# A change to a kernel

A Trainium2 kernel in raw Bass. Each change is traced through the code before it is run; then its result is given, and at the end why.

## The inputs

From the reference program:

~~~python
D_MODEL = 1024
BATCH = 1
SEQ = 1024
DEPTH = 1
MIX_WIDTH = D_MODEL // 2
HG_KEY_DIM = 128
HG_HEADS = MIX_WIDTH // HG_KEY_DIM
HG_VAL_DIM = MIX_WIDTH // HG_HEADS
HG_KEY_WIDTH = HG_HEADS * HG_KEY_DIM
HG_WIDTH = HG_HEADS * HG_VAL_DIM
HG_CHUNK = 64
DIFF_HEAD_DIM = 64
DIFF_HEADS = MIX_WIDTH // (2 * DIFF_HEAD_DIM)
DIFF_QK_WIDTH = DIFF_HEADS * 2 * DIFF_HEAD_DIM
DIFF_V_WIDTH = DIFF_HEADS * 2 * DIFF_HEAD_DIM
Q_BLOCK = 128
IN_WIDTH = 2 * HG_KEY_WIDTH + 2 * HG_WIDTH + 2 * DIFF_QK_WIDTH + 2 * DIFF_V_WIDTH + 2 * D_MODEL
RMS_EPS = 1e-6
kernel_name = "hybrid_hgrn2_diffattn_gated_block"
_drawn_inputs = setup_inputs
def setup_inputs(seed: int = 0) -> dict:
    key = jax.random.key(seed)
    ks = jax.random.split(key, 20)
    f32 = jnp.float32
    n = lambda k, shape, s: jax.random.normal(k, shape, f32) * s
    return {
        "x": n(ks[0], (BATCH, SEQ, D_MODEL), 1.0),
        "c": n(ks[1], (BATCH, D_MODEL), 1.0),
        "w_ada": n(ks[2], (DEPTH, D_MODEL, 3 * D_MODEL), D_MODEL ** -0.5),
        "b_ada": n(ks[3], (DEPTH, 3 * D_MODEL), 0.01),
        "g_pre": 1.0 + n(ks[4], (DEPTH, D_MODEL), 0.02),
        "g_post": 1.0 + n(ks[5], (DEPTH, D_MODEL), 0.02),
        "w_in": n(ks[6], (DEPTH, D_MODEL, IN_WIDTH), D_MODEL ** -0.5),
        "lb_logits": n(ks[7], (DEPTH + 1, HG_KEY_WIDTH), 0.5),
        "hg_norm_gain": 1.0 + n(ks[8], (DEPTH, HG_WIDTH), 0.02),
        "lambda_q1": n(ks[9], (DEPTH, DIFF_HEAD_DIM), 0.1),
        "lambda_k1": n(ks[10], (DEPTH, DIFF_HEAD_DIM), 0.1),
        "lambda_q2": n(ks[11], (DEPTH, DIFF_HEAD_DIM), 0.1),
        "lambda_k2": n(ks[12], (DEPTH, DIFF_HEAD_DIM), 0.1),
        "diff_norm_gain": 1.0 + n(ks[13], (DEPTH, DIFF_V_WIDTH), 0.02),
        "w_branch_a": n(ks[14], (DEPTH, HG_WIDTH, D_MODEL), HG_WIDTH ** -0.5),
        "w_branch_b": n(ks[15], (DEPTH, DIFF_V_WIDTH, D_MODEL), DIFF_V_WIDTH ** -0.5),
        "w_out": n(ks[16], (DEPTH, D_MODEL, D_MODEL), D_MODEL ** -0.5),
    }
def setup_inputs(seed=0):
    import zlib
    import numpy as np
    out = dict(_drawn_inputs(seed))
    spreads = {}
    factors = {'b_ada': 3.826,
     'g_pre': 3.243,
     'g_post': 13.595,
     'hg_norm_gain': 31.342,
     'lambda_q1': 27.691,
     'lambda_k1': 41.558,
     'lambda_k2': 37.352,
     'diff_norm_gain': 38.007,
     'lambda_q2': 8.0}
    for name, (base, spread) in spreads.items():
        noise = np.random.default_rng([zlib.crc32(name.encode()), seed]).standard_normal(out[name].shape)
        drawn = base * np.exp(spread * noise) if base else spread * noise
        out[name] = __import__('jax').numpy.asarray(drawn.astype(out[name].dtype))
    for name, factor in factors.items():
        out[name] = (out[name] * factor).astype(out[name].dtype)
    return out
~~~

## The kernel

This version passes the check below. Parts that the changes do not touch are left out, as marked.

~~~python
from contextlib import ExitStack
import numpy as np
import concourse.bass as bass
from concourse import mybir
ALU = mybir.AluOpType
ACT = mybir.ActivationFunctionType
AX_X = mybir.AxisListType.X
F32 = mybir.dt.float32
F32R = mybir.dt.float32r
I32 = mybir.dt.int32
P = 128
D = 1024
S = 1024
KT = D // P
NT = S // P
HALF = 512
HEADS = 4
# ... lines 18 to 32 left out
GROUPS = 4 * (HEADS + 2)
# ... lines 34 to 41 left out
def tile_of(g, j):
    r, pair = divmod(g, 4)
    if r < HEADS:
        return PAIRS[pair][j], r
    return ("ma" if r == HEADS else "mb"), 2 * pair + j
# ... lines 47 to 65 left out
ROUND_SLOTS = 2 * ROUND
ROWS = [7, 6, 5, 4, 3, 2, 1, 0]
QK_AT = [2, 7, 12, 17, 22, 27, 32, 36]
EXP_AT = [4, 9, 14, 19, 24, 29, 34, 37]
COMB_AT = [6, 11, 16, 21, 26, 31, 35, 39]
# ... lines 71 to 83 stand in the diff
SUM_LOW_AT = {17: M6, 21: M5, 26: M7, 30: M4}
EVICT_AT = {19: (2, 0), 23: (2, 1), 27: (3, 0), 29: (3, 1)}
SECOND = [2, 3, 4, 7, 0, 1, 5, 6]
PIECES = [(0, 2), (2, 4), (4, 8)]
def units(m):
    out = []
    for h in range(HEADS):
        s = m - ROUND_SLOTS * (h + 1)
        for name, at in (("dvt", DVT_AT), ("ssb", SSB_AT)):
            out += [(name, h, z) for z in range(2) if s == at[z]]
        for p, i in enumerate(ROWS):
            if s == PV_AT[p]:
                out.append(("pv", h, i))
            if s == QK_AT[p]:
                out.append(("qk", h, i))
            out += [("tr", h, 2 * i + half) for half, at in enumerate(TR_AT[p]) if s == at]
    for h in range(HEADS):
        s = m - ROUND_SLOTS * h
        if s in LEV_AT:
            out.append(("lev", h, LEV_AT.index(s)))
        for name, at in (("vt", VT_AT), ("kt", KT_AT), ("st", ST_AT), ("o", O_AT), ("ssa", SSA_AT)):
            out += [(name, h, z) for z in range(2) if s == at[z]]
    return out
def attention(m, at):
    return [(h, z) for h in range(HEADS) for z in range(len(at)) if m == ROUND_SLOTS * (h + 1) + at[z]]
def recurrence(m, at, first=None):
    return [(h, z) for h in range(HEADS) for z in range(len(at))
            if m == ROUND_SLOTS * h + (first if first and h == 0 else at)[z]]
ORDER = [u for m in range(SLOTS) for u in units(m)]
AT = {u: n for n, u in enumerate(ORDER)}
BANK_Y = {"ssa": "act", "pv": "act", "kt": "act", "o": "act", "lev": "dve", "st": "dve"}
BANK_X = {"tr": "act", "vt": "act", "dvt": "act", "ssb": "act"}
# ... lines 116 to 120 left out
    return before(u, [k for k, e in BANK_Y.items() if e == "act"])
def y_dve(u):
    return before(u, [k for k, e in BANK_Y.items() if e == "dve"])
# ... lines 124 to 131 left out
def build(nc, x, c, w_ada, b_ada, g_pre, g_post, w_in, lb_logits, hg_norm_gain, lambda_q1, lambda_k1,
          lambda_q2, lambda_k2, diff_norm_gain, w_branch_a, w_branch_b, w_out, out):
    ctx = ExitStack()
    with ctx:
        BLOCK = 4096
        START = SCRATCH + 128
        def block_at(name, at, n=1, dt=F32, shape=None):
            return nc.alloc_sbuf_tensor_at(name, shape or [P, int(n * 1024)], dt, offset=START + int(at * BLOCK))
# ... lines 140 to 155 left out
        snap_b = block_at("snap_b", 35.5, 0.5)
        q = block_at("q", 36)
        k = block_at("k", 37)
        f = block_at("f", 38)
# ... lines 160 to 165 stand in the diff
        gate_a = block_at("gate_a", 42)
        stage = block_at("stage", 43)
        dq = block_at("dq", 44)
        dk = block_at("dk", 45)
        va_tok = block_at("va_tok", 46)
        p0 = [block_at(f"p0_{n}", 47 + n) for n in range(2)]
        p1 = block_at("p1", 49)
        at = block_at("at", 50)
        gate_b = block_at("gate_b", 51)
# ... lines 175 to 180 stand in the diff
        acc_g = block_at("acc_g", 53)
        Y_AT = [36, 38, 40, 41, 43, 37, 39, 42]
        y = [block_at(f"y{m}", Y_AT[m]) for m in range(KT)]
        y_all = block_at("y_all", 44, 8)
        sb = [y_all[:, m * S:(m + 1) * S] for m in range(KT)]
        o_raw = [[block_at(f"o_raw{b}{h}", (0, 12)[b] + h) for h in range(HEADS)] for b in range(2)]
# ... lines 187 to 203 left out
        def small(name, n, dt=F32):
            t = nc.alloc_sbuf_tensor_at(name, [P, n], dt, offset=small_at[0])
            small_at[0] += 4 * ((n + 7) // 8 * 8)
            return t
# ... lines 208 to 213 stand in the diff
        def col(n):
            used[0] += n
            return cols[:, used[0] - n:used[0]]
        c_col, b_mod, b_gate = col(KT), col(2 * KT), col(KT)
        pre_col, post_col = col(KT), col(KT)
        gain_a, gain_b, lb_raw = col(HEADS), col(HEADS), col(2 * HEADS)
# ... lines 220 to 225 left out
        lb_diff, lb, one_less_lb = col(HEADS), col(HEADS), col(HEADS)
# ... lines 227 to 232 left out
        o_dram = [nc.dram_tensor(f"o_kept{b}", [HEADS, P, S], F32).ap() for b in "ab"]
        pj = [ctx.enter_context(nc.psum_tensor(f"pj{n}", [P, HALF], F32)) for n in range(2)]
        sp = ctx.enter_context(nc.psum_tensor("sp", [P, 2, 1024], F32))
        bx = ctx.enter_context(nc.psum_tensor("bx", [P, HALF], F32))
        by = ctx.enter_context(nc.psum_tensor("by", [P, HALF], F32))
        def sem(name):
            return ctx.enter_context(nc.semaphore(name))
# ... lines 240 to 245 left out
        s_const = sem("s_const")
        s_sigc = sem("s_sigc")
# ... lines 248 to 279 left out
        s_unit = {n: sem("s_u_" + n) for n in ("ssa", "pv", "tr", "ssb", "vt", "lev", "kt", "dvt", "st", "o", "br", "qk")}
# ... lines 281 to 283 left out
        s_max = sem("s_max")
        s_nm = sem("s_nm")
        s_exp = sem("s_exp")
        s_comb = sem("s_comb")
        s_upd = sem("s_upd")
# ... lines 289 to 294 stand in the diff
        s_obh = sem("s_obh")
        s_kept = [sem(f"s_kept{b}") for b in "ab"]
        s_or = [sem(f"s_or{b}") for b in "ab"]
        s_ohi = [sem(f"s_ohi{b}") for b in "ab"]
        s_olo = [sem(f"s_olo{b}") for b in "ab"]
# ... lines 300 to 322 left out
        nc_ok = nc.allow_non_contiguous_dma(reason="columns of small vectors")
        ctx.enter_context(nc_ok)
        block = ctx.enter_context(nc.Block())
        mod_bank = sp[:, 1, HALF:2 * HALF]
        br_banks = [by, bx, sp[:, 1, 0:HALF], sp[:, 1, HALF:2 * HALF]]
        first_banks = [[by[:, :], bx[:, :]], [pj[0][:, :], pj[1][:, :]],
                       [sp[:, 0, 0:HALF], sp[:, 0, HALF:2 * HALF]], [sp[:, 1, 0:HALF], mod_bank]]
        XT_BANKS = [0, 1, 2, 3, 4, 5, 6, 0, 4, 5, 6, 4, 5, 6, 4, 5]
        xt_bank = [[first_banks[j][th] for th in range(2) for j in range(4)][n] for n in XT_BANKS]
        def part(t, n):
            return t[:, n * HALF:(n + 1) * HALF]
# ... lines 334 to 339 left out
            v = y_all[:, :].rearrange("p (k n) -> p k n", k=KT)
            return v[:, 4 * kh:4 * kh + 4, (t + 4 * j) * P:(t + 4 * j + 1) * P]
        def in_four(t):
            return t.rearrange("p (k n) -> p k n", k=4)
        def y_free(eng, e):
# ... lines 345 to 351 stand in the diff
        @block.sync
        def _(sp_):
            def load_w(g):
                for m in range(4):
                    j, kh = divmod(m, 2)
# ... lines 357 to 360 left out
            def load_wb(m):
# ... lines 362 to 367 left out
                sp_.dma_start(wb_raw[m % 2][:, :].rearrange("p (k n) -> p k n", k=HEADS),
# ... lines 369 to 390 left out
            for g in range(2, GROUPS):
# ... lines 392 to 403 left out
                if pair == 3 and 1 <= r <= HEADS:
                    sp_.wait_ge(s_oah, 2 * r)
                    sp_.dma_start(o_dram[0][r - 1], oa[:, :]).then_inc(s_kept[0], 16)
                if pair == 1 and 2 <= r <= HEADS + 1:
                    sp_.wait_ge(s_obh, 2 * (r - 1))
                    sp_.dma_start(o_dram[1][r - 2], ob[:, :]).then_inc(s_kept[1], 16)
            for b in range(2):
                sp_.wait_ge(s_kept[b], 16 * HEADS)
# ... lines 412 to 415 left out
            for h in range(HEADS):
                sp_.dma_start(o_raw[0][h][:, :], o_dram[0][h]).then_inc(s_or[0], 16)
            sp_.wait_ge(s_proj, use(STEPS - PROD + M5) + 1)
            for h in range(HEADS):
                sp_.dma_start(o_raw[1][h][:, :], o_dram[1][h]).then_inc(s_or[1], 16)
            def load_wo(n, dst, kh, nh):
                src = w_out[0, kh * HALF:(kh + 1) * HALF, nh * HALF:(nh + 1) * HALF].rearrange("(k p) n -> p k n", p=P)
# ... lines 423 to 426 left out
            sp_.wait_ge(s_olo[0], HEADS)
            load_wo(0, b_raw[M1], 0, 0)
            for m in range(2, 2 * KT):
# ... lines 430 to 436 left out
                if m == 10:
                    sp_.wait_ge(s_unit["br"], 16)
# ... lines 439 to 450 left out
            sp_.dma_start(out_v[(NT - 1) * P:NT * P, HALF:D], part(last, 1)).then_inc(s_out[1], 16)
            sp_.wait_ge(s_fin, NT + 1)
            sp_.dma_start(out_v[(NT - 1) * P:NT * P, 0:HALF], part(last, 0)).then_inc(s_out[1], 16)
# ... lines 454 to 456 left out
        N_CONST = 10 + 2 + 6 + 6
        @block.gpsimd
        def _(pool):
            def select(view, pattern, base, mult, fill, op=ALU.is_ge):
                pool.affine_select(out=view, in_=view, compare_op=op, fill=fill, base=base,
                                   pattern=pattern, channel_multiplier=mult).then_inc(s_const, 1)
                done[0] += 1
            done = [0]
            for t, v in [(ident, 0.0), (causal, 0.0), (ones, 1.0)] + [(m, 1.0) for m in masks] + [(sc, 0.0)]:
                pool.memset(t[:, :], v).then_inc(s_const, 1)
                done[0] += 1
            pool.wait_ge(s_const, done[0])
# ... lines 469 to 472 left out
            pool.wait_ge(s_const, done[0])
# ... lines 474 to 487 left out
            def low(v, g, raw):
# ... lines 489 to 492 left out
                pool.tensor_tensor(w_lo[slot(v)][:, :], raw[:, :], w_hi[slot(v)][:, :].bitcast(F32),
                                   ALU.subtract).then_inc(s_wlo, 1)
# ... lines 495 to 498 left out
            def first_sum(g):
                for e in (0, 2):
                    pool.wait_ge(s_wq[g % 2][e], 16 * (g // 2 + 1))
                combine(w_raw[g % 2][2], w_raw[g % 2][0], w_raw[g % 2][2], ALU.subtract)
            def weights(g, m):
# ... lines 504 to 513 left out
                elif m == M6:
# ... lines 515 to 517 left out
                    combine(a12, a12, a22, ALU.subtract)
                    ring_free(v)
                    combine(s2, a22, a21, ALU.subtract)
# ... lines 521 to 540 left out
            def wb_low(m):
                z = m % 2
                if m < 2:
                    pool.wait_ge(s_kept[0], 16 * HEADS)
                pool.wait_ge(s_wbhi, m + 1)
                pool.tensor_tensor(wb_lo[z][:, :], wb_raw[z][:, :], wb_hi[z][:, :].bitcast(F32),
                                   ALU.subtract).then_inc(s_wblo, 1)
# ... lines 548 to 554 left out
            def low_y(v, raw):
                ring_free(v)
                pool.wait_ge(s_whj, act_highs(v) + 1)
                pool.tensor_tensor(in_four(w_lo[slot(v)][:, :]), raw, in_four(w_hi[slot(v)][:, :].bitcast(F32)),
                                   ALU.subtract).then_inc(s_wlo, 1)
            s2 = in_four(y_sum[:, :])
            for t in range(PAIRS_OUT):
# ... lines 562 to 566 left out
                if t == 0:
                    pool.wait_ge(s_ysum, 2 * KT)
                    combine_y(a12, a12, a22, ALU.subtract)
                    low_y(v + M6, s2)
                else:
# ... lines 572 to 574 left out
                    combine_y(a12, a12, a22, ALU.subtract)
# ... lines 576 to 581 left out
        def _(pe):
            def unit(u):
# ... lines 584 to 592 left out
                if name == "qk":
# ... lines 594 to 599 left out
                    for c0 in range(0, w, HALF):
                        c1_ = min(c0 + HALF, w)
                        for m in range(2):
# ... lines 603 to 605 left out
                            if c1_ == w:
                                last.then_inc(s_unit["qk"], 1)
                    return
                if name == "tr":
                    i, half = divmod(n, 2)
                    pe.wait_ge(s_comb, row_no(h, i) + 1)
                    for kk in range(4 * half, min(i + 1, 4 * half + 4)):
                        last = pe.transpose(bx[:, (kk % 4) * P:(kk % 4 + 1) * P], p0[i % 2][:, kk * P:(kk + 1) * P],
                                            ident[:, :])
                elif name == "pv":
                    i = n
                    pe.wait_ge(s_xa, x_act(("tr", h, 2 * i + (i >= 4))) + 1)
                    for kk in range(i + 1):
                        last = pe.matmul(by[:, 0:P], va_tok[:, kk * P:(kk + 1) * P], at[:, kk * P:(kk + 1) * P],
                                         start=(kk == 0), stop=(kk == i))
                elif name in ("vt", "dvt"):
# ... lines 622 to 625 left out
                    for kk in range(4):
                        cc = 4 * n + kk
                        last = pe.transpose(bx[:, kk * P:(kk + 1) * P], stage[:, cc * P:(cc + 1) * P], ident[:, :])
                elif name == "lev":
# ... lines 630 to 636 left out
                    for cc in range(NT):
                        for z in range(2):
                            zs = slice(cc * P + 64 * z, cc * P + 64 * z + 64)
                            zp = slice(64 * z, 64 * z + 64)
                            if n == 0:
                                last = pe.matmul(by[zp, cc * 64:(cc + 1) * 64], k[:, zs], q[:, zs], start=True, stop=True)
                            elif n < 7:
                                qv = q[:, zs].rearrange("p (b s j) -> p b s j", s=2, j=LEVELS[n - 1])[:, :, 1, :]
                                last = pe.matmul(by[zp, cc * 32:(cc + 1) * 32], k[:, zs], qv, start=True, stop=True)
                            elif z == 0:
                                last = pe.matmul(by[zp, cc * 64:(cc + 1) * 64], k[:, zs],
                                                 q[:, cc * P + 64:(cc + 1) * P], start=True, stop=True)
                elif name == "kt":
                    pe.wait_ge(s_upd, 8 * h + 8)
                    for kk in range(4):
                        cc = 4 * n + kk
                        last = pe.transpose(by[:, kk * P:(kk + 1) * P], k[:, cc * P:(cc + 1) * P], ident[:, :])
                elif name == "st":
                    pe.wait_ge(s_ya, y_act(("kt", h, n)) + 1)
                    for cc in range(4 * n, min(4 * n + 4, NT - 1)):
                        cs = slice(cc * P, (cc + 1) * P)
                        last = pe.matmul(by[:, (cc % 4) * P:(cc % 4 + 1) * P], kt[:, cs], v_tok[:, cs], start=True, stop=True)
                elif name == "o":
                    pe.wait_ge(s_yd, y_dve(("st", h, 1)) + 1)
                    for cc in range(4 * n, 4 * n + 4):
                        cs = slice(cc * P, (cc + 1) * P)
                        dst = by[:, (cc % 4) * P:(cc % 4 + 1) * P]
                        last = pe.matmul(dst, v_tok[:, cs], sc[:, cs], start=True, stop=(cc == 0))
# ... lines 665 to 675 stand in the diff
            pe.transpose(mod_bank[:, 0:VECS], vec_rows[0:VECS, :], ident[0:VECS, 0:VECS]).then_inc(s_vect, 1)
            def x_block(n):
                half, kk = divmod(n, KT)
                if n == 0:
# ... lines 680 to 690 left out
            def mod_columns(p):
# ... lines 692 to 695 left out
                for z in range(2):
                    for e in range(a, b):
                        c0 = 2 * P * a + z * P * (b - a) + P * (e - a)
                        last = pe.matmul(mod_bank[:, KT * z + e:KT * z + e + 1], acc[:, c0:c0 + P], ones[:, 0:1],
# ... lines 700 to 712 left out
            pe.wait_ge(s_const, N_CONST)
# ... lines 714 to 716 left out
            for _ in range(2):
                pe.matmul(first_banks[3][0], ident[:, :], sc[:, 0:HALF], start=True, stop=True)
# ... lines 719 to 782 left out
            for m in range(4 * PROD, SLOTS):
                if m == 53:
                    pe.wait_ge(s_agd, KT)
                    for e in range(KT):
                        last = pe.matmul(bx[:, e:e + 1], acc_g[:, e * P:(e + 1) * P], ones[:, 0:1], start=True, stop=True)
# ... lines 788 to 793 left out
            def branch(n):
# ... lines 795 to 803 left out
                elif n < 4:
                    pe.wait_ge(s_exp, 2 * NT * HEADS)
# ... lines 806 to 808 left out
                for h in range(HEADS):
                    pe.wait_ge(s_olo[b], h + 1)
                    hs = slice(h * P, (h + 1) * P)
                    os_ = slice(h * S + half * HALF, h * S + (half + 1) * HALF)
                    pe.matmul(bank[:, :], wb_hi[z][:, hs], o_hi[b][:, os_], start=(h == 0), stop=False)
                    pe.matmul(bank[:, :], wb_hi[z][:, hs], o_lo[b][:, os_], start=False, stop=False)
                    last = pe.matmul(bank[:, :], wb_lo[z][:, hs], o_hi[b][:, os_], start=False, stop=(h == HEADS - 1))
                last.then_inc(s_unit["br"], 1)
# ... lines 817 to 829 left out
        def _(act):
# ... lines 831 to 845 left out
            def scale_x(t):
                x_t = x_in[:, t * D:(t + 1) * D]
                act.activation(x_t, x_t, ACT.Copy, scale=r_x[:, t:t + 1]).then_inc(s_xnb, 1)
            def x_out(n):
                half, kk = divmod(n, KT)
                act.wait_ge(s_xtr, n + 1)
                act.activation(part(xq[kk // 4][half], kk % 4), xt_bank[n], ACT.Copy).then_inc(s_xt, 1)
# ... lines 853 to 859 left out
            def block_high(e):
                kh, th, kk = e // 8, e // 4 % 2, e % 4
                act.wait_ge(s_b, e + 1)
                act.activation(part(b_hi[HI_OF[kh][th]], kk), part(xq[kh][th], kk), ACT.Copy).then_inc(s_bh, 1)
# ... lines 864 to 866 left out
                    affine(e)
                    block_high(e - 1)
                block_high(e1 - 1)
            square(0)
# ... lines 871 to 876 stand in the diff
            square(2)
            square(3)
            root(0)
            for t in range(4, NT):
# ... lines 881 to 905 left out
            def first_out(j, th):
# ... lines 907 to 910 left out
                act.activation(part((f, q, stage, gate_a)[j], th), first_banks[j][th], ACT.Copy).then_inc(s_pja, 1)
            def sum_high(m, raw):
                act.activation(b_hi[m][:, :], raw[:, :], ACT.Copy).then_inc(s_bhi[m], 1)
            def event(n):
# ... lines 915 to 920 left out
                if m == M1:
                    if g > 2:
                        act.wait_ge(s_pjd, dve_reads(n - PROD + M7 - M1))
                    act.activation(snap_a[:, :], bank[:, :], ACT.Copy).then_inc(s_pja, 1)
                elif m == M6:
                    if g > 2:
                        act.wait_ge(s_pjd, dve_reads(n - PROD + M3 - M6))
                    act.activation(snap_b[:, :], bank[:, :], ACT.Copy).then_inc(s_pja, 1)
                elif m == M5:
                    act.wait_ge(s_pjd, dve_reads(n + M2 - M5))
                    act.activation(snap_a[:, :], bank[:, :], ACT.Copy).then_inc(s_pja, 1)
                elif g >= GROUPS:
# ... lines 933 to 936 left out
                    act.activation(part(rows_o[t % 2][1], 0), bank[:, :], ACT.Copy).then_inc(s_pja, 1)
                else:
                    name, e = tile_of(g, 1)
                    dst = home(g, 1, 0)
                    if name == "q":
                        act.wait_ge(s_unit["o"], 2 * r)
                    elif name == "hg" and r:
                        act.wait_ge(s_oah, 2 * r)
                    elif name == "dq" and r:
                        act.wait_ge(s_unit["qk"], 16 * r)
# ... lines 947 to 954 left out
                    elif name == "mb":
                        act.wait_ge(s_obh, 2 * HEADS)
                    act.activation(dst, bank[:, :], ACT.Sigmoid if name == "mb" else ACT.Copy).then_inc(s_pja, 1)
            gates = [0]
            def gate_sig(gate, half):
                if gates[0]:
                    act.wait_ge(s_gm, gates[0])
                act.activation(sig[:, :], part(gate, half), ACT.Sigmoid).then_inc(s_gs, 1)
                gates[0] += 1
            def forget(r, half):
                if r:
                    act.wait_ge(s_unit["ssa"], 2 * r)
# ... lines 967 to 980 left out
                act.activation(part(k, half), part(k, half), ACT.Copy, scale=one_less_lb[:, r:r + 1])
# ... lines 982 to 989 left out
            def weight_high(n):
# ... lines 991 to 1004 left out
                act.activation(w_hi[slot(v)][:, :], raw[:, :], ACT.Copy).then_inc(s_whj, 1)
            def exps(h, i):
# ... lines 1007 to 1009 left out
                act.activation(nm[:, 2 * (i % 2):2 * (i % 2) + 2], mx[:, 0:2], ACT.Copy, scale=-0.125).then_inc(s_nm, 1)
                act.wait_ge(s_nm, no + 1)
                for m in range(2):
                    if m == 0 and no >= 2:
                        act.wait_ge(s_unit["tr"], tr_count(no - 1))
                    if m == 1 and no > 0:
                        act.wait_ge(s_comb, no)
                    dst = p0[i % 2] if m == 0 else p1
                    act.activation(dst[:, 0:w], sp[:, m, 0:w], ACT.Exp, bias=nm[:, 2 * (i % 2) + m:2 * (i % 2) + m + 1],
                                   scale=0.125, accum_out=den[:, 2 * (i % 2) + m:2 * (i % 2) + m + 1]).then_inc(s_exp, 1)
            def unit(u):
                name, h, n = u
                if name == "tr":
                    i, half = divmod(n, 2)
                    w = min(4, i + 1 - 4 * half) * P
                    act.wait_ge(s_unit["tr"], before(u, ["tr"]) + 1)
                    if half == 0 and row_no(h, i) > 0:
                        act.wait_ge(s_unit["pv"], row_no(h, i))
                    act.activation(at[:, half * HALF:half * HALF + w], bx[:, 0:w], ACT.Copy).then_inc(s_xa, 1)
                elif name == "pv":
                    act.wait_ge(s_unit["pv"], row_no(h, n) + 1)
                    if n == ROWS[0] and h:
                        act.wait_ge(s_kept[1], 16 * h)
# ... lines 1033 to 1038 stand in the diff
                    if h == 0:
                        act.wait_ge(s_t3, 1)
                    act.activation(part(va_tok, n), bx[:, :], ACT.Copy).then_inc(s_xa, 1)
                elif name == "kt":
                    act.wait_ge(s_unit["kt"], 2 * h + n + 1)
                    act.activation(part(kt, n), by[:, :], ACT.Copy).then_inc(s_ya, 1)
                elif name == "o":
                    act.wait_ge(s_unit["o"], 2 * h + n + 1)
                    if n == 0 and h:
                        act.wait_ge(s_kept[0], 16 * h)
                    act.activation(part(oa, n), by[:, :], ACT.Copy).then_inc(s_ya, 1)
                elif name == "ssa":
                    act.wait_ge(s_unit["ssa"], 2 * h + n + 1)
                    act.activation(part(rms, n), by[:, :], ACT.Copy, scale=UP * RS / P, bias=EPS * RS).then_inc(s_ya, 1)
                elif name == "ssb":
                    act.wait_ge(s_unit["ssb"], 2 * h + n + 1)
                    if n:
                        act.wait_ge(s_obh, 2 * h + 1)
                    act.activation(sig[:, :], bx[:, :], ACT.Copy, scale=UP * RS / P, bias=EPS * RS).then_inc(s_xa, 1)
            def o_high(b):
                act.wait_ge(s_or[b], 16 * HEADS)
                act.wait_ge(s_proj, use(STEPS - PROD + (M2 if b == 0 else M7)) + 1)
                for h in range(HEADS):
                    act.activation(o_hi[b][:, h * S:(h + 1) * S], o_raw[b][h][:, :], ACT.Copy).then_inc(s_ohi[b], 1)
            def wb_high(m):
                z = m % 2
                act.wait_ge(s_wb[z], 16 * (m // 2 + 1))
                if m >= 2:
                    act.wait_ge(s_unit["br"], 2 * (m - 1))
                act.activation(wb_hi[z][:, :], wb_raw[z][:, :], ACT.Copy).then_inc(s_wbhi, 1)
# ... lines 1069 to 1072 left out
            for m in range(2 * PROD, SLOTS + 2):
                n, z = divmod(m, 2)
                for h, e in attention(m, ROOTB_AT):
                    act.wait_ge(s_rvb, 2 * h + e + 1)
                    act.activation(sig[:, :], sig[:, :], ACT.Sqrt).then_inc(s_rtb, 1)
# ... lines 1078 to 1086 left out
                for h, e in recurrence(m, GATEA_AT, GATEA_0):
# ... lines 1088 to 1096 left out
                for h, e in attention(m, GATEB_AT):
# ... lines 1098 to 1105 left out
                for h, e in recurrence(m, F_AT):
                    forget(h, e)
                g, x = divmod(n, PROD)
                if z == 1 and x == 0 and g > 4 * (HEADS + 1):
                    for p, j, half in ((M2, 0, 0), (M7, 1, 1), (M3, 0, 1)):
                        merge_gate(g - 1, p, j, half)
                if z == 1 and x in (1, 2, 3, 4) and 4 * (HEADS + 1) <= g < GROUPS:
                    merge_gate(g - 4, *((M2, 0, 0), (M4, 1, 0), (M7, 1, 1), (M3, 0, 1))[x - 1])
                for h, p in attention(m, EXP_AT):
                    exps(h, ROWS[p])
# ... lines 1116 to 1121 stand in the diff
                for h, e in attention(m, SQB_AT):
# ... lines 1123 to 1128 stand in the diff
                        act.wait_ge(s_t2, 4)
                    elif e == M5:
                        act.wait_ge(s_t1, 4)
                    elif e == M7:
# ... lines 1133 to 1145 left out
            def y_high(n):
# ... lines 1147 to 1160 left out
                act.activation(in_four(w_hi[slot(v)][:, :]), raw, ACT.Copy).then_inc(s_whj, 1)
            for n in range(4 * KT):
                if n % 2 == 0 and 2 <= n < 4 * KT - 2:
                    wb_high(n // 2 + 1)
                if n == 6:
                    act.wait_ge(s_olo[0], HEADS)
                    act.wait_ge(s_wo[0], 16)
                    sum_high(M1, b_raw[M1])
                if n == 10:
                    act.wait_ge(s_olo[1], HEADS)
                    act.wait_ge(s_t1, 5)
                    sum_high(M5, b_raw[M5])
                if n == 18:
                    act.wait_ge(s_t2, 5)
                    act.wait_ge(s_unit["br"], 16)
                    sum_high(M6, b_raw[M4])
                    act.wait_ge(s_gb, 1)
                    act.activation(gp_row[:, 0:HALF], pj[0][:, :], ACT.Copy)
                    act.activation(gp_row[:, HALF:D], pj[1][:, :], ACT.Copy).then_inc(s_gpr, 1)
# ... lines 1180 to 1182 left out
                if n == 24:
                    act.activation(t_o, ones[:, 0:1], ACT.Sqrt)
                if n == 26:
                    act.wait_ge(s_t3, 2)
                    act.activation(m7_hi[:, :], m7_raw[:, :], ACT.Copy).then_inc(s_bhi[M7], 1)
# ... lines 1188 to 1198 left out
            act.wait_ge(s_unit["br"], 4 * KT)
# ... lines 1200 to 1225 left out
        def _(dve):
# ... lines 1227 to 1234 left out
            dve.tensor_tensor(lb_diff, lb_raw[:, 0:HEADS], lb_raw[:, HEADS:2 * HEADS], ALU.subtract).then_inc(s_lb, 1)
            dve.wait_ge(s_sigc, 1)
# ... lines 1237 to 1266 left out
            def block_low(e):
# ... lines 1268 to 1270 left out
                dve.tensor_tensor(part(b_lo[m], kk), part(xq[kh][th], kk), part(b_hi[m], kk).bitcast(F32),
                                  ALU.subtract).then_inc(s_bl, 1)
# ... lines 1273 to 1305 left out
            for kk in range(4):
                dve.tensor_tensor(part(b_raw[M5], kk), part(xq[0][1], kk), part(xq[0][0], kk), ALU.subtract).then_inc(s_t1, 1)
# ... lines 1308 to 1311 left out
            for kk in range(4):
                dve.tensor_tensor(part(b_raw[M6], kk), part(xq[1][1], kk), part(b_raw[M5], kk), ALU.subtract).then_inc(s_t2, 1)
            dve.wait_ge(s_t2, 4)
            dve.tensor_tensor(b_raw[M4][:, :], xq[1][0][:, :], b_raw[M6][:, :], ALU.subtract).then_inc(s_t4, 1)
            dve.wait_ge(s_proj, 4)
            dve.tensor_tensor(b_raw[M7][:, :], xq[1][1][:, :], xq[0][1][:, :], ALU.subtract).then_inc(s_t3, 1)
            def sum_low(m, raw):
# ... lines 1319 to 1325 stand in the diff
                r = g // 4
                if m not in ADDED:
                    return
                j, half = {M2: (0, 0), M7: (1, 1), M3: (0, 1)}[m]
                snap = snap_b if m == M3 else snap_a
# ... lines 1331 to 1340 left out
                if name == "f":
                    dve.wait_ge(s_unit["st"], 2 * r)
                elif name == "q":
                    dve.wait_ge(s_unit["o"], 2 * r)
                elif name == "i" and r:
                    dve.wait_ge(s_unit["dvt"], 2 * r)
                elif name == "i":
                    dve.wait_ge(s_blo[M6], 1)
                elif name == "dv":
                    dve.wait_ge(s_unit["vt"], 2 * (r + 1))
                elif name == "dq" and r:
                    dve.wait_ge(s_unit["qk"], 16 * (r - 1) + 8)
                elif name == "dk" and r:
                    dve.wait_ge(s_unit["qk"], 16 * r)
# ... lines 1355 to 1364 left out
                elif name == "mb":
                    dve.wait_ge(s_obh, 2 * HEADS)
# ... lines 1367 to 1370 left out
            def gate_mul(gate, half):
                gates[0] += 1
                dve.wait_ge(s_gs, gates[0])
                dve.tensor_tensor(part(gate, half), part(gate, half), sig[:, :], ALU.mult).then_inc(s_gm, 1)
# ... lines 1375 to 1383 left out
            def unit(u):
                name, h, n = u
                if name == "qk":
                    i, w = n, (n + 1) * P
                    no = row_no(h, i)
                    dve.wait_ge(s_unit["qk"], 2 * no + 2)
# ... lines 1390 to 1393 left out
                elif name == "lev":
                    dve.wait_ge(s_unit["lev"], 8 * h + n + 1)
                    if n == 0:
                        if h:
                            dve.wait_ge(s_unit["o"], 2 * h)
                        for z in range(2):
                            zp = slice(64 * z, 64 * z + 64)
                            dst = sc[zp, :].rearrange("p (c t) -> p c t", c=NT)[:, :, 64 * z:64 * z + 64]
                            src = by[zp, :].rearrange("p (c t) -> p c t", c=NT)
# ... lines 1403 to 1406 left out
                    else:
# ... lines 1408 to 1413 left out
                        if g == 64:
                            dst = sc[0:64, :].rearrange("p (c s j) -> p c s j", c=NT, s=2)[:, :, 1, :]
                            ins = dve.tensor_copy(dst, by[0:64, :].rearrange("p (c j) -> p c j", c=NT))
                        else:
                            for z in range(2):
# ... lines 1419 to 1421 left out
                                src = by[zp, 0:NT * 32].rearrange("p (c b j) -> p c b j", c=NT, j=g)
                                ins = dve.copy_predicated(dst, mask.to_broadcast([64, NT, 32 // g, g]), src)
                        ins.then_inc(s_yd, 1)
                        pairs = fs[g].rearrange("p (b s) -> p b s", s=2)
                        then(dve.tensor_tensor(fs[2 * g], pairs[:, :, 0], pairs[:, :, 1], ALU.mult))
                elif name == "st":
# ... lines 1428 to 1433 stand in the diff
                        dst, src = st[:, cc * P:(cc + 1) * P], by[:, (cc % 4) * P:(cc % 4 + 1) * P]
                        if cc == 0:
                            ins = dve.tensor_copy(dst, src)
                        else:
                            ins = dve.scalar_tensor_tensor(out=dst, in0=st[:, (cc - 1) * P:cc * P], scalar=f128_[:, cc:cc + 1],
# ... lines 1439 to 1446 left out
            def clip_b(h, e):
                dve.wait_ge(s_ya, y_act(("pv", h, 0 if e else 4)) + 1)
# ... lines 1449 to 1452 left out
                dve.tensor_scalar((sig, p1)[e][:, 0:HALF], part(ob, 1 - e), BIG, -BIG, ALU.min, ALU.max).then_inc(s_clipb, 1)
# ... lines 1454 to 1456 left out
            def combine(h, i):
# ... lines 1458 to 1460 left out
                then(dve.tensor_scalar(p1[:, 0:w], p1[:, 0:w], rden[:, 1:2], neg_lam, ALU.mult, ALU.mult))
                dve.scalar_tensor_tensor(out=p0[i % 2][:, 0:w], in0=p0[i % 2][:, 0:w], scalar=rden[:, 0:1], in1=p1[:, 0:w],
# ... lines 1463 to 1466 left out
            def o_low(b):
                for h in range(HEADS):
# ... lines 1469 to 1472 left out
                    dve.tensor_tensor(o_lo[b][:, cut], o_raw[b][h][:, :], o_hi[b][:, cut].bitcast(F32),
                                      ALU.subtract).then_inc(s_olo[b], 1)
            for m in range(2 * PROD, SLOTS + 2):
# ... lines 1476 to 1478 left out
                for h, e in attention(m, FINB_AT):
                    dve.wait_ge(s_rtb, 2 * h + e + 1)
                    half = 1 - e
                    finish(part(ob, half), sig[:, :], gain_b[:, h:h + 1], part(gate_b, half), s_obh)
                for h, p in attention(m, COMB_AT):
                    combine(h, ROWS[p])
                for h, e in recurrence(m, MULA_AT, MULA_0):
                    gate_mul(gate_a, 1 - e)
                for h, e in attention(m, MULB_AT):
                    gate_mul(gate_b, 1 - e)
                if m < SLOTS:
                    for u in units(m):
# ... lines 1491 to 1496 stand in the diff
                for h, e in recurrence(m, FINA_AT):
                    dve.wait_ge(s_rta, 2 * h + e + 1)
                    finish(part(oa, e), part(rms, e), gain_a[:, h:h + 1], part(gate_a, e), s_oah)
                for h, e in attention(m, CLIPB_AT):
                    clip_b(h, e)
                for h, e in attention(m, OVERB_AT):
                    dve.wait_ge(s_xa, x_act(("ssb", h, e)) + 1)
                    over(sig[:, :], s_rvb)
# ... lines 1505 to 1521 left out
                if m == 61:
                    dve.wait_ge(s_lame, 1)
                    then(dve.tensor_tensor(neg_lam, lam_exp[:, 1:2], lam_exp[:, 0:1], ALU.subtract))
                    then(dve.tensor_scalar(neg_lam, neg_lam, -LAM_INIT, None, ALU.add))
                if m == 54:
                    dve.wait_ge(s_gps, 1)
                    then(dve.tensor_tensor(gate_col, bx[:, 0:KT], b_gate, ALU.add))
# ... lines 1529 to 1532 left out
            def combine_w(m, a, b, done):
                dve.tensor_tensor(b_raw[m][:, :], a[:, :], b[:, :], ALU.subtract).then_inc(done, 1)
            def low_w(m, raw, done):
                dve.wait_ge(s_bhi[m], done)
                dve.tensor_tensor(b_lo[m][:, :], raw[:, :], b_hi[m][:, :].bitcast(F32), ALU.subtract).then_inc(s_blo[m], 1)
            b11, b12, b21, b22 = [y_tile(j, kh, 0) for j in range(2) for kh in range(2)]
            s2 = in_four(y_sum[:, :])
            for n in range(4 * KT):
# ... lines 1541 to 1549 left out
                dve.wait_ge(s_unit["br"], n + 1)
# ... lines 1551 to 1557 left out
                if n == 6:
                    dve.wait_ge(s_olo[1], HEADS)
# ... lines 1560 to 1581 left out
                if n == 24:
                    dve.wait_ge(s_ysum, KT)
                    dve.tensor_tensor(m7_raw[:, :], wo_22[:, :], wo_12[:, :], ALU.subtract).then_inc(s_t3, 1)
                if n == 27:
                    dve.wait_ge(s_bhi[M7], 2)
                    dve.tensor_tensor(m7_lo[:, :], m7_raw[:, :], m7_hi[:, :].bitcast(F32), ALU.subtract).then_inc(s_blo[M7], 1)
                if n == 28:
                    dve.wait_ge(s_ysum, KT + 4)
                    dve.tensor_tensor(b21, b11, b21, ALU.subtract).then_inc(s_dsum, 1)
                if n == 29:
                    low_w(M4, b_raw[M4], 2)
                if n == 30:
                    dve.wait_ge(s_dsum, 1)
                    dve.wait_ge(s_ysum, 2 * KT - 2)
                    dve.tensor_tensor(s2[:, 0:2, :], b22[:, 0:2, :], b21[:, 0:2, :], ALU.subtract).then_inc(s_dsum, 1)
                    dve.tensor_tensor(s2[:, 3:4, :], b22[:, 3:4, :], b21[:, 3:4, :], ALU.subtract).then_inc(s_dsum, 1)
            dve.wait_ge(s_ysum, 2 * KT)
            dve.tensor_tensor(s2[:, 2:3, :], b22[:, 2:3, :], b21[:, 2:3, :], ALU.subtract).then_inc(s_dsum, 1)
# ... lines 1600 to 1618 left out
            def sums_y(t):
                a11, a12, a21, a22 = [y_tile(j, kh, t) for j in range(2) for kh in range(2)]
                dve.tensor_tensor(a21, a11, a21, ALU.subtract).then_inc(s_dsum, 1)
                dve.wait_ge(s_dsum, 2 * t + 4)
                dve.wait_ge(s_wlo, use(STEPS + PROD * (t - 1) + M6) + 1)
                dve.tensor_tensor(s2, a22, a21, ALU.subtract).then_inc(s_dsum, 1)
# ... lines 1625 to 1663 left out
def kernel(**inputs):
# ... lines 1665 to 1668 left out
    for name in _INS:
        a = np.ascontiguousarray(inputs[name])
        arrays[f"in_{name}"] = a
        args.append(nc.dram_tensor(f"in_{name}", a.shape, mybir.dt.from_np(a.dtype), kind="ExternalInput").ap())
# ... lines 1673 to 1676 left out
~~~

## The check

Each version is built for the chip and then run in the instruction-level simulator with its race detector on. The run must end, and the outputs must be finite and agree with the reference within bounds. A version can fail by a data race, a semaphore race, a deadlock, NaN or inf, wrong values, a read of memory that it has not written, or a refusal by the build. The simulator fills memory that was never written with NaN and refuses most reads of bytes that still belong to an earlier tile.

## Change 1, to the kernel above

~~~diff
--- before.py
+++ after.py
@@ -71,13 +71,14 @@
 TR_AT = [(8, 9), (13, 14), (18, 19), (23, 24), (28,), (33,), (37,), (41,)]
 PV_AT = [11, 16, 21, 26, 30, 35, 39, 43]
 DVT_AT = (0, 3)
-SSB_AT = (34, 50)
+SSB_AT = (35, 50)
+SQL_A_AT, SQL_B_AT = (61, 62), (33, 48)
 CLIPB_AT, SQB_AT, OVERB_AT, ROOTB_AT, FINB_AT = (30, 45), (31, 46), (42, 51), (45, 53), (46, 54)
 GATEB_AT, MULB_AT = (10, 13), (11, 14)
 F_AT = (10, 13)
 LEV_AT = [18, 23, 28, 32, 37, 41, 45, 48]
-VT_AT, KT_AT, ST_AT, O_AT, SSA_AT = (21, 26), (50, 51), (53, 54), (56, 57), (61, 63)
-CLIPA_AT, SQA_AT, OVERA_AT, ROOTA_AT, FINA_AT = (58, 59), (59, 60), (63, 70), (73, 73), (75, 76)
+VT_AT, KT_AT, ST_AT, O_AT, SSA_AT = (21, 26), (50, 51), (53, 54), (56, 57), (62, 64)
+CLIPA_AT, SQA_AT, OVERA_AT, ROOTA_AT, FINA_AT = (58, 59), (59, 60), (65, 70), (73, 73), (75, 76)
 GATEA_AT, MULA_AT = (25, 28), (26, 29)
 GATEA_0, MULA_0 = (30, 33), (31, 34)
 SUM_HIGH_AT = {16: M6, 20: M5, 24: M7, 28: M4}
@@ -160,6 +161,8 @@
         kt = block_at("kt", 38)
         sc = block_at("sc", 39)
         v_tok = block_at("v_tok", 40)
+        sqa_hi = block_at("sqa_hi", 40, 1, F32R)
+        sqa_lo = block_at("sqa_lo", 37, 1, F32R)
         f2 = block_at("f2", 41, 0.5)
         st = block_at("st", 41)
         rms = block_at("rms", 41)
@@ -175,6 +178,8 @@
         oa = block_at("oa", 52)
         ob = block_at("ob", 53)
         sig = block_at("sig", 54, 0.5)
+        sqb_hi = block_at("sqb_hi", 41.5, 0.5, F32R)
+        sqb_lo = [block_at("sqb_lo0", 54, 0.5, F32R), block_at("sqb_lo1", 49, 0.5, F32R)]
         vec_rows = block_at("vec_rows", 52, 1, F32, [P, P])
         lam_in = block_at("lam_in", 52.5, 0.5, F32, [P, 4, 64])
         ada_g = [block_at(f"ada_g{n}", 47 + n) for n in range(4)]
@@ -208,6 +213,7 @@
         ident = small("ident", P)
         causal = small("causal", P)
         ones = small("ones", P)
+        ones_r = small("ones_r", P, F32R)
         cols = small("cols", 256)
         masks = [small(f"mask{n}", 64) for n in range(len(LEVELS) - 1)]
         used = [0]
@@ -289,6 +295,8 @@
         s_sqb = sem("s_sqb")
         s_clipa, s_clipb = sem("s_clipa"), sem("s_clipb")
         s_sqa = sem("s_sqa")
+        s_sqah, s_sqal = sem("s_sqah"), sem("s_sqal")
+        s_sqbh, s_sqbl = sem("s_sqbh"), sem("s_sqbl")
         s_rva, s_rvb = sem("s_rva"), sem("s_rvb")
         s_rta, s_rtb = sem("s_rta"), sem("s_rtb")
         s_oah = sem("s_oah")
@@ -345,7 +353,7 @@
             eng.wait_ge(s_unit["o"], 2 * HEADS)
             if e == 4:
                 eng.wait_ge(s_unit["dvt"], 2 * HEADS)
-            elif e == 5:
+            elif e in (2, 5):
                 eng.wait_ge(s_unit["ssa"], 2 * HEADS)
             elif e in (3, 7):
                 eng.wait_ge(s_oah, 2 * HEADS)
@@ -665,11 +673,13 @@
                         if cc > 0:
                             last = pe.matmul(dst, st[:, (cc - 1) * P:cc * P], q[:, cs], start=False, stop=True)
                 elif name == "ssa":
-                    pe.wait_ge(s_sqa, 2 * h + n + 1)
-                    last = pe.matmul(by[:, :], ones[:, :], k[:, n * HALF:(n + 1) * HALF], start=True, stop=True)
+                    pe.wait_ge(s_sqal, 2 * h + n + 1)
+                    pe.matmul(by[:, :], ones_r[:, :], part(sqa_hi, n), start=True, stop=False)
+                    last = pe.matmul(by[:, :], ones_r[:, :], part(sqa_lo, n), start=False, stop=True)
                 elif name == "ssb":
-                    pe.wait_ge(s_sqb, 2 * h + n + 1)
-                    last = pe.matmul(bx[:, :], ones[:, :], (sig, p1)[n][:, 0:HALF], start=True, stop=True)
+                    pe.wait_ge(s_sqbl, 2 * h + n + 1)
+                    pe.matmul(bx[:, :], ones_r[:, :], sqb_hi[:, :], start=True, stop=False)
+                    last = pe.matmul(bx[:, :], ones_r[:, :], sqb_lo[n][:, :], start=False, stop=True)
                 last.then_inc(s_unit[name], 1)
             pe.wait_ge(s_const, N_IDENT)
             pe.wait_ge(s_small, 7 * 16)
@@ -871,6 +881,8 @@
             square(1)
             act.wait_ge(s_vec, 1)
             act.activation(c_sig, c_col, ACT.Sigmoid).then_inc(s_sigc, 1)
+            act.wait_ge(s_const, N_CONST)
+            act.activation(ones_r[:, :], ones[:, :], ACT.Copy).then_inc(s_sigc, 1)
             act.wait_ge(s_lb, 1)
             act.activation(lb, lb_diff, ACT.Sigmoid).then_inc(s_sigc, 1)
             act.activation(one_less_lb, lb_diff, ACT.Sigmoid, scale=-1.0).then_inc(s_sigc, 1)
@@ -1033,6 +1045,8 @@
                     act.activation(ob[:, n * P:(n + 1) * P], by[:, 0:P], ACT.Copy).then_inc(s_ya, 1)
                 elif name == "vt":
                     act.wait_ge(s_unit["vt"], 2 * h + n + 1)
+                    if h:
+                        act.wait_ge(s_unit["ssa"], 2 * h)
                     act.activation(part(v_tok, n), bx[:, :], ACT.Copy).then_inc(s_xa, 1)
                 elif name == "dvt":
                     act.wait_ge(s_unit["dvt"], 2 * h + n + 1)
@@ -1116,6 +1130,9 @@
                 for h, e in recurrence(m, SQA_AT):
                     act.wait_ge(s_clipa, 2 * h + e + 1)
                     act.activation(part(k, e), part(k, e), ACT.Square, scale=DOWN).then_inc(s_sqa, 1)
+                    act.wait_ge(s_unit["o"], 2 * h + 2)
+                    act.wait_ge(s_sqa, 2 * h + e + 1)
+                    act.activation(part(sqa_hi, e), part(k, e), ACT.Copy).then_inc(s_sqah, 1)
                 for h, e in recurrence(m, ROOTA_AT):
                     act.wait_ge(s_rva, 2 * h + e + 1)
                     act.activation(part(rms, e), part(rms, e), ACT.Sqrt).then_inc(s_rta, 1)
@@ -1123,6 +1140,12 @@
                     act.wait_ge(s_clipb, 2 * h + e + 1)
                     t = (sig, p1)[e][:, 0:HALF]
                     act.activation(t, t, ACT.Square, scale=DOWN).then_inc(s_sqb, 1)
+                    if e == 0 and h < HEADS - 1:
+                        act.wait_ge(s_rta, 2 * h + 2)
+                    if e:
+                        act.wait_ge(s_unit["ssb"], 2 * h + 1)
+                    act.wait_ge(s_sqb, 2 * h + e + 1)
+                    act.activation(sqb_hi[:, :], t, ACT.Copy).then_inc(s_sqbh, 1)
                 if m in SUM_HIGH_AT:
                     e = SUM_HIGH_AT[m]
                     if e == M6:
@@ -1319,7 +1342,7 @@
                 dve.wait_ge(s_bhi[m], 1)
                 dve.tensor_tensor(b_lo[m][:, :], raw[:, :], b_hi[m][:, :].bitcast(F32), ALU.subtract).then_inc(s_blo[m], 1)
             dve.wait_ge(s_gain, 1)
-            dve.wait_ge(s_sigc, 3)
+            dve.wait_ge(s_sigc, 4)
             dve.wait_ge(s_const, N_CONST)
             def event(n):
                 g, m = divmod(n, PROD)
@@ -1428,6 +1451,8 @@
                     dve.wait_ge(s_unit["st"], 2 * h + n + 1)
                     if n == 0:
                         dve.wait_ge(s_upd, 8 * h + 8)
+                        if h:
+                            dve.wait_ge(s_unit["ssb"], 2 * h)
                     else:
                         dve.wait_ge(s_yd, y_dve(("st", h, 0)) + 1)
                     for cc in range(4 * n, min(4 * n + 4, NT - 1)):
@@ -1491,6 +1516,13 @@
                         unit(u)
                 for h, e in recurrence(m, CLIPA_AT):
                     clip_a(h, e)
+                for h, e in recurrence(m, SQL_A_AT):
+                    dve.wait_ge(s_sqah, 2 * h + e + 1)
+                    dve.tensor_tensor(part(sqa_lo, e), part(k, e), part(sqa_hi, e).bitcast(F32), ALU.subtract).then_inc(s_sqal, 1)
+                for h, e in attention(m, SQL_B_AT):
+                    dve.wait_ge(s_sqbh, 2 * h + e + 1)
+                    dve.tensor_tensor(sqb_lo[e][:, :], (sig, p1)[e][:, 0:HALF], sqb_hi[:, :].bitcast(F32),
+                                      ALU.subtract).then_inc(s_sqbl, 1)
                 for h, e in recurrence(m, OVERA_AT):
                     dve.wait_ge(s_ya, y_act(("ssa", h, e)) + 1)
                     over(part(rms, e), s_rva)
~~~

### Trace

1. The diff, hunk by hunk.
 - Schedule: SSB (34,50)→(35,50), SSA (61,63)→(62,64), OVERA 63→65; new SQL_A (61,62) and SQL_B (33,48).
 - Buffers: `sqa_hi` block 40, `sqa_lo` block 37; `sqb_hi` block 41.5 (half); `sqb_lo` blocks 54 and 49 (halves); `ones_r` small, 512 B.
 - Semaphores `s_sqah, s_sqal, s_sqbh, s_sqbl`.
 - `y_free`: e=2 now waits ssa.
 - PE: ssa and ssb become two F32R matmuls each.
 - ACT: `ones_r` copy; vt waits ssa; Copies into `sqa_hi` and `sqb_hi`.
 - DVE: `s_sigc` 4; st waits ssb; two subtractions.

2. Slot frame. Products are M1..M7, so a group of PROD=7 products takes 14 slots and a round of four groups takes 56. `range(4 * PROD, SLOTS)` and the event code `name == "f"` waiting `2 * r` fit that. The recurrence of head h is in round h, and its slots 56 to 76 are slots 0 to 20 of round h+1. Attention h is in round h+1.

3. `ones_r`. ACT waits `s_const, N_CONST` before reading `ones`, which Pool fills; the printed Pool constant code waits only on `s_const`. ACT then increments s_sigc for c_sig, ones_r, lb and one_less_lb, four in all, and DVE waits 4. DVE's earlier `wait_ge(s_sigc, 1)` still names c_sig. PE reads `ones_r` only after s_sqal or s_sqbl, from DVE after its 4-wait. Closed.

4. Is `sqa_lo` on top of `k` a hazard? The subtraction reads `part(k, e)` and writes the same addresses, one element to one element, with equal patterns. Before it, ACT has read k into `sqa_hi` (s_sqah), and k's Square was waited by `s_sqa, 2h+e+1`. The old reader of k, the ssa matmul, now reads `sqa_lo`. The next writer, `forget(r, half)`, waits ssa 2r. For y[5] at block 37, `y_free` waits ssa 8. Closed.

5. Does `sqa_hi` at block 40 destroy `v_tok`? Its readers are st and o on PE; ACT waits `s_unit["o"], 2h+2`, that is both halves (slots 56, 57), at slot 59. The next v_tok write is vt of head h+1, at slot 21, which waits ssa 2h in its own index; those were issued at slots 62 and 64, slots 6 and 8 of that round. y[2] is also block 40, and `elif e in (2, 5)` covers it. Closed.

6. Slots of ssa. ACT makes hi at 59 and 60, DVE lo at 61 and 62, PE multiplies at 62 and 64. DVE's iteration 62 also runs `combine(h, 7)` (COMB 6), whose exps are ACT's slot 4. Nothing there needs the ssa of slot 62. PV starts at slot 11, after 8, so bank `by` keeps its order. OVERA at 65 and 70 follows 64. No cycle found.

7. Slots of ssb. e=0: clip 30, square and hi 31, lo 33, matmul 35, over 42. e=1: clip 45, square and hi 46, lo 48, matmul 50, over 51. The single `sqb_hi` is protected by `s_unit["ssb"], 2h+1` before e=1. `sqb_lo[0]` is `sig` in place and `sqb_lo[1]` is `p1` in place, the same bytes PE read before. The ssb eviction into `sig` waits ssb. Closed. Operands of both matmuls are F32R, the output is a full 512-column bank, and start/stop form one group. ACT and DVE write the F32R buffers by Copy and subtract. That closes legality.

8. `sqb_hi` at 41.5 is the upper half of blocks used by `st`, `rms` and y[3]. `f2` takes only 41.0 to 41.5.
 - `st`: head h's DVE eviction at slot 53 waits ssb 2h; in round h the only attention heads so far are 0..h-1, giving exactly 2h. For h=0 nothing has been written there. Closed.
 - `rms` of head h: root at 73 is slot 17 of round h+1, finish at 75 and 76 is slots 19 and 20. The hi write at slot 31 waits `s_clipb`, raised by DVE's clip at slot 30, behind the finishes in DVE's queue, which the Trainium skill (TensorE) calls strict FIFO. `s_rta, 2h+2` adds the roots for h<3; for h=3 the finish had itself waited s_rta, so the chain still holds. Closed.

9. Does y[3] = `block_at("y3", 41)` overlap live data? `Y_AT[3]` is 41, 4096 bytes, so its second half (columns 512 to 1023) is exactly `sqb_hi`. `tile_of(g, j)`: r=4 gives "ma" and index `2 * pair + j`. Group 17 is r=4, pair=1, so j=1 gives e=3. Group 17 covers products n=119..125, slots 238 to 251, which is slots 14 to 27 of round 4 (base 224), with at most a few slots of delay.

10. Where do "ma" tiles live? `home` is left out. The indices are informative: `y_free` waits o for every e, dvt for e=4 (block 43, stage), ssa for e=2 and 5 (blocks 40 and 37, `sqa_hi` and k), oah for e=3 and 7 (blocks 41 and 42, rms and gate_a). Those are waits for tiles written as soon as head 3's recurrence is done, in round 4. The alternative area `y_all` (44..51) holds dq, dk, va_tok, p0, p1 and at, which attention 3 is still using in round 4; "mb" waits `s_obh, 2 * HEADS` for its own destination. So "ma" e=3 resides in y[3].

11. Until when is y[3] live? `merge_gate(g - 4, ...)` is called for g from 20 to 23, so group 17's tile is merged in group 21, round 5, slots 14 on. Its raw values must survive round 4 from about slot 28 to the end.

12. Attention of h=3 runs in round 4. At m=224+31=255 ACT runs `act.activation(sqb_hi[:, :], t, ACT.Copy)` and at m=270 again for e=1. Neither has a guard for y[3], and a wait would not help, since the live content is overwritten between its write and its read. For heads 0 to 2 no y tile exists yet, so only the last head does the damage. y[3]'s second half then holds scaled squares of `ob` where the gate's pre-activation belonged.

13. Would it appear as a race first? DVE's last write of y[3] half 1 (`M7: (1, 1)`) lies in group 17, ahead of DVE's clip at slot 30; ACT waits s_clipb before its Square and the hi copy. ACT's own copy into the tile (M4) fills half 0, which shares no byte with `sqb_hi`. PE's ssb reads end before ACT evicts ssb at slot 50, and round 5's merging follows in ACT's queue. The accesses look ordered, so the detector has little to report. No cycle and no unwritten bytes arise, and squares are finite.

14. Weighing. Everything of branch a, and of branch b for heads 0 to 2, closes. The certain fault is the aliasing of `sqb_hi` with y[3] in round 4: one eighth of the gate channels, over half of the positions, are replaced by unrelated finite numbers on every schedule. The unseen line is `home`, inferred from `y_free`. The forecast is wrong values; a race over block 41.5 is the lesser alternative.

Verdict before the run: it gives wrong values (chance of passing: 17 in 100).

### Result

The version read memory that it had not written, or went out of bounds.

~~~text
RuntimeError: Attempt to read data for sbuf tensor y3_159 (id: 116) accessed memory that's potentially conflicting with
  - sqb_hi_146 (line 140, 
~~~

## Trying a fix

Step 12 found this: attention 3 fills `sqb_hi`, at 41.5, while `y[3]`, at 41, is live. The message, cut after "(line 140, ", names a read of `y3_159` against `sqb_hi_146`; line 140 is `block_at`'s return. `p1`'s upper half, idle below row 4, can hold it.

~~~diff
--- before.py
+++ after.py
@@ -179,5 +179,5 @@
         ob = block_at("ob", 53)
         sig = block_at("sig", 54, 0.5)
-        sqb_hi = block_at("sqb_hi", 41.5, 0.5, F32R)
+        sqb_hi = block_at("sqb_hi", 49.5, 0.5, F32R)
         sqb_lo = [block_at("sqb_lo0", 54, 0.5, F32R), block_at("sqb_lo1", 49, 0.5, F32R)]
         vec_rows = block_at("vec_rows", 52, 1, F32, [P, P])
~~~

From row 3 on, `exps` and `combine` touch at most 512 columns of `p1`; `exps` of row 3 waits for row 4's `combine`, ahead of slot 31. The next head's `exps` follows ACT's `ssb` eviction, and "mb" waits `s_obh`. `sqb_lo[1]` ends at 49.5. The waits kept for block 41 add no cycle. The risk is a left-out buffer that shares block 49, or a later fault that the first one hid. Chance of passing: 82 in 100.

The patched version passed the check.

The run confirms that `sqb_hi` can stand at 49.5 for every head; the patched version was not run on a chip. The patch cures the overlap and keeps the two-part sums and every slot. Two waits now guard nothing: `st`'s on `s_unit["ssb"], 2 * h` and ACT's on `s_rta, 2 * h + 2`; no run tried it without them. By the code, the upper half of a `p0` buffer would likely serve too.

## Why change 1 failed

The rule is the check's own: it "refuses most reads of bytes that still belong to an earlier tile". Likely the refused read is the one in the merging of the gates, since `merge_gate` and `home` are not printed.

Before the change nothing printed wrote another tensor to block 41 between the filling of `y[3]` and its merging: the `ssb` product read `sig` and `p1` directly.

A chip would likely be harmed too (not run): if the left-out merging reads `y[3]` as step 11 infers, half of that tile of the gate would be computed from scaled squares of clipped `ob`.

The trace in hindsight. Steps 8 to 12 hold where they place the overlap. Step 13's sentence "No cycle and no unwritten bytes arise, and squares are finite" is not contradicted by the run, but as a list of what could stop the run it is incomplete. The false step is step 14's forecast of wrong values, which rests on it.

It assumed that the simulator would let the tile be read through its own name after another tensor had written those bytes. It tested for ordering and for unwritten memory, but never for ownership, a case that the check names. The read is refused before any output can be compared.

Step 12 is right that a wait would not help; the patched version moves the buffer and adds no wait. Step 13's finding that the accesses look ordered is consistent with the result, since no race was reported.

To carry over. When a new buffer is laid over a tile that is written before and read after the new buffer's use, check the last trip of the loop separately, and expect this simulator to refuse the read through the old name before any values are compared.
